# A change to a kernel

A Trainium2 kernel in Tile for eight cores. Each change is traced through the code before it is run; then its result is given, and at the end why.

## The inputs

From the reference program:

~~~python
D_MODEL = 1024
BATCH = 1
SEQ = 1024
DEPTH = 2
CTX_LEN = 256
GRID_W = 64
HGRN_HEADS = 8
HGRN_HEAD_DIM = D_MODEL // HGRN_HEADS
CHUNK = 64
CONV_WIDTH = 3
FFN_HIDDEN = ((8 * D_MODEL + 3 * 256 - 1) // (3 * 256)) * 256
N_HGRN_LAYERS = (DEPTH + 1) // 2
N_CONV_LAYERS = DEPTH // 2
N_MOD = 6
EPS = 1e-6
F_FLOOR = 1e-6
kernel_name = "hybrid_hgrn2_shortconv_dit_trunk"
_drawn_inputs = setup_float32
def setup_float32(seed: int = 0) -> dict:
    key = jax.random.key(0)
    ks = jax.random.split(key, 16)
    d = D_MODEL
    def nrm(k, shape, scale):
        return scale * jax.random.normal(k, shape, jnp.float32)
    return {
        "x": nrm(ks[0], (BATCH, SEQ, d), 1.0),
        "c": nrm(ks[1], (BATCH, d), 1.0),
        "ctx": nrm(ks[2], (BATCH, CTX_LEN, d), 1.0),
        "c_ctx": nrm(ks[3], (d,), 1.0),
        "ada_w": nrm(ks[4], (DEPTH, d, N_MOD * d), 0.5 * d ** -0.5),
        "ada_b": nrm(ks[5], (DEPTH, N_MOD * d), 0.01),
        "norm_w": 1.0 + nrm(ks[6], (DEPTH, 4, d), 0.05),
        "hgrn_w_in": nrm(ks[7], (N_HGRN_LAYERS, d, 5 * d), d ** -0.5),
        "hgrn_w_out": nrm(ks[8], (N_HGRN_LAYERS, d, d), d ** -0.5),
        "hgrn_gnorm": 1.0 + nrm(ks[9], (N_HGRN_LAYERS, HGRN_HEAD_DIM), 0.05),
        "hgrn_lb": 1.0 + nrm(ks[10], (N_HGRN_LAYERS, HGRN_HEADS * HGRN_HEAD_DIM), 0.5),
        "conv_w_in": nrm(ks[11], (N_CONV_LAYERS, d, 3 * d), d ** -0.5),
        "conv_w": nrm(ks[12], (N_CONV_LAYERS, CONV_WIDTH, d), CONV_WIDTH ** -0.5),
        "conv_w_out": nrm(ks[13], (N_CONV_LAYERS, d, d), d ** -0.5),
        "ffn_w_in": nrm(ks[14], (DEPTH, d, 2 * FFN_HIDDEN), d ** -0.5),
        "ffn_w_out": nrm(ks[15], (DEPTH, FFN_HIDDEN, d), FFN_HIDDEN ** -0.5),
    }
def setup_float32(seed=0):
    import zlib
    import numpy as np
    out = dict(_drawn_inputs(seed))
    spreads = {}
    factors = {'ctx': 37.297, 'c_ctx': 26.881, 'hgrn_gnorm': 8.731}
    for name, (base, spread) in spreads.items():
        noise = np.random.default_rng([zlib.crc32(name.encode()), seed]).standard_normal(out[name].shape)
        drawn = base * np.exp(spread * noise) if base else spread * noise
        out[name] = __import__('jax').numpy.asarray(drawn.astype(out[name].dtype))
    for name, factor in factors.items():
        out[name] = (out[name] * factor).astype(out[name].dtype)
    return out
def setup_inputs():
    return {k: jnp.asarray(v).astype(jnp.bfloat16) for k, v in setup_float32(0).items()}
~~~

## The kernel

This version passes the check below. Parts that the changes do not touch are left out, as marked.

~~~python
import numpy as np
import ml_dtypes
import concourse.bass as bass
import concourse.tile as tile
from concourse import mybir
from concourse.masks import make_identity
from concourse.libnrt import PhysicalAddress, get_dma_mask_from_physical
A = mybir.AluOpType
AF = mybir.ActivationFunctionType
F32 = mybir.dt.float32
BF = mybir.dt.bfloat16
I32 = mybir.dt.int32
U8 = mybir.dt.uint8
ALL = [list(range(8))]
PSUM = bass.MemoryType.PSUM
EPS = 1e-6
def input_shard_spec():
    return {
        "ffn_w_out": (None, "hbm", None),
        "conv_w_out": (None, "hbm", None),
        "conv_w": (None, None, "hbm"),
    }
def kernel(tc, ins, outs):
# ... lines 24 to 32 left out
    pid = nc.sync.partition_id()
    par = pid % 2
    V, ACT, PE, PL = nc.vector, nc.scalar, nc.tensor, nc.gpsimd
    pc = tc.alloc_tile_pool(name="pc", bufs=1)
    pH = tc.alloc_tile_pool(name="pH", bufs=1, side="right")
    pA = tc.alloc_tile_pool(name="pA", bufs=1, side="right")
    a2a = pc.tile([128, 8, 128], BF, name="a2a")
    G1 = pc.tile([128, 8, 2, 2], F32, name="G1")
    G2 = pc.tile([128, 8, 10], F32, name="G2")
    hcs = [[pc.tile([128, 2, 8, 64], BF, name=f"hc{s}{h}") for h in range(2)] for s in range(3)]
    yrs = [[[pc.tile([128, 4, 64], BF, name=f"yr{s}{h}{k}") for k in range(2)] for h in range(2)] for s in range(3)]
    hx = [pA.tile([128, 8, 4, 160], BF, name=f"hx{k}") for k in range(2)]
    wf = pc.tile([128, 8, 1024], BF, name="wf")
    barG = pc.tile([128, 8, 1], F32, name="barG")
    shared = [a2a[:], G1[:], G2[:], hx[0][:], hx[1][:]] + [t[:, 1] for p in hcs for t in p] + [t[:] for p in yrs for q in p for t in q] + [wf[:], barG[:]]
    ident = pc.tile([128, 128], BF, name="ident")
    make_identity(nc, ident[:])
    mask = pH.tile([128, 5, 256], U8, name="mask")
    dmask = pH.tile([128, 256], BF, name="dmask")
    ones = pc.tile([128, 128], BF, name="ones")
    V.memset(ones[:], 1.0)
    with tc.collective(replica_groups=ALL, shared_outs=shared, sems=30) as cc:
        semi = iter(range(30))
        def p2p(dst, src, acq):
            s = cc.sems[next(semi)]
            for arm in tc.SwitchCoreId([mybir.EngineType.Pool], n=128):
                me = arm.pa
                peer = PhysicalAddress(me.node_id, me.rid, me.pnc ^ 1)
                m = get_dma_mask_from_physical(me.phys, peer.phys)
                cc.remote_dma(dst, src, remote_sem=s, pid=peer.pnc, routing_id=peer.rid, dma_engine_mask=m)
            cc.wait_inc(s, 16, acquire=[acq])
        def newton(pool, ss, shape, n, tag):
            m = pool.tile(shape, F32, name=tag + "m", tag=tag + "m")
            V.tensor_scalar(m[:], ss, 1.0 / n, EPS, A.mult, A.add)
            t = pool.tile(shape, F32, name=tag + "t", tag=tag + "t")
            y = pool.tile(shape, F32, name=tag + "y", tag=tag + "y")
            V.tensor_scalar(y[:].bitcast(I32), m[:].bitcast(I32), -0.5, 0x5f3759df, A.mult, A.add)
            for _ in range(2):
                V.scalar_tensor_tensor(t[:], y[:], -0.5, y[:], A.mult, A.mult)
                V.tensor_tensor(t[:], t[:], m[:], A.mult)
                V.scalar_tensor_tensor(y[:], t[:], 1.5, y[:], A.add, A.mult)
            return y
        ps = tc.alloc_tile_pool(name="ps1", bufs=1, space=PSUM)
        def mmt():
            return ps.tile([128, 512], F32, name="mm", tag="mm", bufs=3)
        def sct(n=64):
            return ps.tile([128, 8, n], F32, name="sc", tag="sc", bufs=2)
        def tpt():
            return ps.tile([128, 1024], BF, name="tp", tag="tp", bufs=3)
        DEPTH = 3
        issued = []
        hold = []
        ET = mybir.EngineType
        ms = tc.manual_schedule(engines={ET.PE, ET.Activation, ET.DVE, ET.Pool})
        ms.__enter__()
        def dma(out, in_):
            i = nc.sync.dma_start(out, in_)
            i = getattr(i, "ins", i)
            if hold:
                tc.add_manual_dep(i, hold.pop().name, mybir.DependencyInfo(
                    mybir.DependencyClass.Sync, mybir.DependencyReason.DATA), reason="after the gather is ready")
            if len(issued) >= DEPTH:
                tc.add_manual_dep(i, issued[-DEPTH].name, mybir.DependencyInfo(
                    mybir.DependencyClass.Sync, mybir.DependencyReason.DATA), reason="pace")
            issued.append(i)
        pdma = nc.gpsimd.dma_start
        sdma = nc.sync.dma_start
        cr = pA.tile([16, 128], BF, name="cr")
        sdma(cr[0:8, :], ins["c"][0].rearrange("(j p) -> j p", p=128))
        sdma(cr[8:16, :], ins["c_ctx"][:].rearrange("(j p) -> j p", p=128))
        xown = pH.tile([128, 1024], BF, name="xown")
        sdma(xown[:], ins["x"][0, bass.ds(pid * 128, 128), :])
        cown = pA.tile([32, 1024], BF, name="cown")
        sdma(cown[:], ins["ctx"][0, bass.ds(pid * 32, 32), :])
        ada0 = pA.tile([128, 8, 256], BF, name="ada0", tag="adc", bufs=2)
        adaw = [ins["ada_w"][l].rearrange("(j p) f -> p j f", p=128) for l in range(2)]
        sdma(ada0[:], adaw[0][:, :, bass.ds(pid * 256, 256)])
        nwr = pA.tile([64, 128], BF, name="nwr")
        pdma(nwr[:], ins["norm_w"].rearrange("l n (j p) -> (l n j) p", p=128))
        abr = pA.tile([96, 128], BF, name="abr")
        pdma(abr[:], ins["ada_b"].rearrange("l (j p) -> (l j) p", p=128))
        W = [pA.tile([128, 8, 128], BF, name=f"W{t}") for t in range(5)]
        win = ins["hgrn_w_in"][0].rearrange("(j p) f -> p j f", p=128)
        for t in (2, 0, 3):
            dma(W[t][:], win[:, :, bass.ds(t * 1024 + pid * 128, 128)])
        cvr = pA.tile([13, 128], BF, name="cvr")
# ... lines 119 to 122 left out
        def fin_load(l, q, pool, tag):
            t = pool.tile([128, 4, 2, 1408], BF, name=f"fi{l}{q}", tag=tag)
            w = ins["ffn_w_in"][l].rearrange("(j p) f -> p j f", p=128)
            for j in range(4):
                for g in range(2):
                    dma(t[:, j, g, :], w[:, 4 * q + j, bass.ds(par * 1408 + g * 2816, 1408)])
            return t
        def ffn_out_load(l, pool, tag):
            t = pool.tile([128, 11, 1024], BF, name=f"fo{l}", tag=tag)
            w = ins["ffn_w_out"][l].rearrange("(j p) f -> p j f", p=128)
            for k in range(0, 11, 2):
                dma(t[:, k:min(11, k + 2), :], w[:, k:min(11, k + 2), :])
            return t
        tp = tpt()
        PE.transpose(tp[:, 0:16], cr[:, :], ident[0:16, 0:16])
        csig = pA.tile([128, 16], F32, name="csig")
        ACT.activation(csig[:], tp[:, 0:16], AF.Sigmoid)
        scT = pA.tile([128, 2, 8], BF, name="scT")
        V.tensor_tensor(scT[:].rearrange("p a b -> p (a b)"), tp[:, 0:16], csig[:], A.mult)
        ssx = pA.tile([128, 2], F32, name="ssx")
        V.memset(ssx[:], 1.0)
        xn = pA.tile([128, 1024], BF, name="xn")
        cn = pA.tile([32, 1024], BF, name="cn")
        ACT.activation(xn[:], xown[:], AF.Square, accum_out=ssx[:, 0:1])
        V.scalar_tensor_tensor(cn[:], cown[:], 1.0, cown[:], A.mult, A.mult, accum_out=ssx[0:32, 1:2])
        mp = mmt()
        for blk in range(2):
# ... lines 150 to 152 left out
        m1 = pA.tile([128, 2, 2], F32, name="m1")
        V.tensor_copy(m1[:].rearrange("p a b -> p (a b)"), mp[:, 0:4])
        s = cc.sems[next(semi)]
        inc = cc.remote_dma_broadcast_einops(G1[:], m1[:], remote_sem=s, repeat="R p a b -> S p R a b")
        cc.wait_inc(s, inc, acquire=[G1[:]])
        r = newton(pA, ssx[:], [128, 2], 1024.0, "nx")
        V.tensor_scalar(xn[:], xown[:], r[:, 0:1], None, A.mult)
        V.tensor_scalar(cn[:], cown[:], r[0:32, 1:2], None, A.mult)
        tp = tpt()
        PE.transpose(tp[:, 0:64], nwr[:, :], ident[0:64, 0:64])
        PE.transpose(tp[:, 64:160], abr[:, :], ident[0:96, 0:96])
        tx = tpt()
        tcx = tpt()
# ... lines 166 to 169 left out
        cst = pc.tile([128, 160], F32, name="cst")
        V.tensor_copy(cst[:], tp[:, 0:160])
        nw = cst[:, 0:64].rearrange("p (l n j) -> p l n j", l=2, n=4)
        ab = cst[:, 64:160]
        mod1 = pH.tile([128, 2, 16], F32, name="mod1")
        aS = pH.tile([128, 2, 8], F32, name="aS")
        for c in range(2):
            V.tensor_tensor(mod1[:, c, :], G1[:].rearrange("p r a b -> p (r a) b")[:, :, c], ab[:, 0:16], A.add)
        for c in range(2):
            V.scalar_tensor_tensor(aS[:, c, :], mod1[:, c, 8:16], 1.0, nw[:, 0, 0, :], A.add, A.mult)
        ho = [pA.tile([128, 4, 160], BF, name=f"ho{k}") for k in range(2)]
        for k in range(2):
            for j4 in range(4):
                j = 4 * k + j4
                last = V.tensor_scalar(ho[k][:, j4, 32:160], tx[:, j * 128:(j + 1) * 128], aS[:, 0, j:j + 1],
                                       mod1[:, 0, j:j + 1], A.mult, A.add)
                ACT.activation(ho[k][:, j4, 0:32], tcx[:, j * 32:(j + 1) * 32], AF.Identity, bias=mod1[:, 1, j:j + 1],
                               scale=aS[:, 1, j:j + 1])
            s = cc.sems[next(semi)]
            inc = cc.remote_dma_broadcast_einops(hx[k][:], ho[k][:], remote_sem=s, repeat="R p a b -> S p R a b")
            cc.wait_inc(s, inc, acquire=[hx[k][:]])
        hold.append(getattr(last, "ins", last))
        for t in (1, 4):
            dma(W[t][:], win[:, :, bass.ds(t * 1024 + pid * 128, 128)])
        adc = []
        for q in range(5):
            t = pA.tile([128, 8, 256], BF, name=f"adc{q}", tag="adc", bufs=2)
            if q < 2:
                dma(t[:], adaw[0][:, :, bass.ds(pid * 512 + 2048 + 256 * q, 256)])
            else:
                dma(t[:], adaw[1][:, :, bass.ds(pid * 768 + 256 * (q - 2), 256)])
            adc.append(t)
        wout = wf
        wo_d = ins["hgrn_w_out"][0].rearrange("(j p) f -> p j f", p=128)
        for q in range(4):
            dma(wout[:, 2 * q:2 * q + 2, :], wo_d[:, 2 * q:2 * q + 2, :])
        f0in = [fin_load(0, q, pc, f"fA{q}") for q in range(2)]
        F = [pH.tile([128, 1280], F32, name=f"F{d}") for d in range(2)]
        K = [pH.tile([128, 1280], BF, name=f"K{d}") for d in range(2)]
        Q = [pH.tile([128, 1024], BF, name=f"Q{d}") for d in range(2)]
        q0 = pH.tile([128, 1024], BF, name="q0")
        vt = pH.tile([128, 10, 128], BF, name="vt")
        gs = pH.tile([128, 8, 128], BF, name="gs")
        hcx = pA.tile([128, 8, 256], BF, name="hcx")
        for k in range(2):
            PL.tensor_copy(hcx[:, 4 * k:4 * k + 4, :].rearrange("p j (r t) -> p j r t", r=8),
                           hx[k][:, :, :, 0:32].rearrange("p r j t -> p j r t"))
        def tok(j, n):
            return hcx[:, j, :] if n == 0 else hx[j // 4][:, 4 * n - 4:4 * n, j % 4, 32:160]
        def tchunk(j, i):
            return hcx[:, j, i * 128:(i + 1) * 128] if i < 2 else hx[j // 4][:, i - 2, j % 4, 32:160]
        def proj_mm(p, t, n, j0, j1):
            for j in range(j0, j1):
                PE.matmul(p[:, 0:256] if n == 0 else p[:], W[t][:, j, :], tok(j, n), start=(j == 0), stop=(j == 7))
        cols = [(0, 256), (256, 768), (768, 1280)]
        def gate_evac(p, d, n):
            lo, hi = cols[n]
            ACT.activation(F[d][:, lo:hi], p[:, 0:hi - lo], AF.Sigmoid)
            ACT.activation(K[d][:, lo:hi], p[:, 0:hi - lo], AF.Sigmoid, scale=-1.0)
            V.tensor_scalar(F[d][:, lo:hi], F[d][:, lo:hi], 1e-6, None, A.max)
        def qmul(d, n):
            V.tensor_tensor(Q[d][:, 512 * n:512 * n + 512], q0[:, 512 * n:512 * n + 512],
                            F[d][:, 256 + 512 * n:768 + 512 * n], A.mult)
        P = pH.tile([128, 8, 128], BF, name="P")
        Pc = pH.tile([128, 256], BF, name="Pc")
        Pd = pH.tile([128, 256], BF, name="Pd")
        T = [F[d][:, 256:] for d in range(2)]
        RC = [pH.tile([128, 256], F32, name=f"RC{d}") for d in range(2)]
        one1 = pH.tile([128, 1], F32, name="one1")
        V.memset(one1[:], 1.0)
        KTc = [pH.tile([128, 2, 128], BF, name=f"KTc{d}") for d in range(2)]
        KTx = [F[d][:, 256:768].bitcast(BF).rearrange("p (a b) -> p a b", a=8) for d in range(2)]
        S0 = [pH.tile([128, 128], F32, name=f"S0{d}") for d in range(2)]
        def blocks(lhs, rhs, view=None):
            t = sct(32)
            for c in range(8):
                for q in range(4):
                    o = c * 128 + q * 32
                    ov, rv = t[q * 32:(q + 1) * 32, c, :], rhs[:, o:o + 32]
                    if view is not None:
                        ov, rv = view(ov), view(rv)
                    PE.matmul(ov, lhs[:, 256 + o:256 + o + 32], rv, start=True, stop=True)
            return t[:].rearrange("p a b -> p (a b)")
        def diag(d):
            t = blocks(K[d], q0)
            if d == 0:
                ACT.activation(Pc[:], t, AF.Copy)
            else:
                V.tensor_tensor(Pd[:], t, dmask[:], A.mult)
        def level(d, l):
            b = 1 << l
            def vw(a, k=1 - d):
                return a.rearrange("p (n two b) -> p n two b", two=2, b=b)[:, :, k, :]
# ... lines 263 to 283 left out
            tn = pH.tile([128, n], F32, name=f"T{l}{d}", tag=f"T{l % 2}{d}")
# ... lines 285 to 294 left out
        def ctx_scan(d):
            if d == 0:
                V.tensor_tensor_scan(RC[0][:, ::-1], F[0][:, 255::-1], one1[:].to_broadcast([128, 256]), 1.0, A.mult, A.mult)
                V.tensor_tensor(K[0][:, 0:255], K[0][:, 0:255], RC[0][:, 1:256], A.mult)
            else:
                V.tensor_tensor_scan(RC[1][:], F[1][:, 0:256], one1[:].to_broadcast([128, 256]), 1.0, A.mult, A.mult)
                V.tensor_tensor(K[1][:, 1:256], K[1][:, 1:256], RC[1][:, 0:255], A.mult)
        def ctx_state(d):
            tp = tpt()
            for i in range(2):
                PE.transpose(tp[:, i * 128:(i + 1) * 128], K[d][:, i * 128:(i + 1) * 128], ident[:])
            ACT.activation(KTc[d][:].rearrange("p a b -> p (a b)"), tp[:, 0:256], AF.Copy)
            p = mmt()
            for i in range(2):
                PE.matmul(p[:, 0:128], KTc[d][:, i, :], vt[:, i, :], start=(i == 0), stop=(i == 1))
            ACT.activation(S0[d][:], p[:, 0:128], AF.Copy)
        m2 = pH.tile([128, 10], F32, name="m2")
        xres = pc.tile([128, 8, 128], F32, name="xres")
        cst2 = pc.tile([128, 13], F32, name="cst2")
        def fillers():
            for i0 in (0, 4, 8):
                n = min(4, 10 - i0)
                p = mmt()
                for i in range(n):
                    for j in range(8):
                        PE.matmul(p[:, i * 128:(i + 1) * 128], tchunk(j, i0 + i), W[1][:, j, :],
                                  start=(j == 0), stop=(j == 7))
                    if i == n - 1:
                        ACT.activation(vt[:, i0:i0 + n, :].rearrange("p a b -> p (a b)"), p[:, 0:n * 128], AF.Copy)
                    yield
            for i0 in (0, 4):
                p = mmt()
                for i in range(4):
                    for j in range(8):
                        PE.matmul(p[:, i * 128:(i + 1) * 128], tchunk(j, 2 + i0 + i), W[4][:, j, :],
                                  start=(j == 0), stop=(j == 7))
                    if i == 3:
                        sg = pA.tile([128, 512], BF, name="sgq", tag="sgq", bufs=2)
                        ACT.activation(sg[:], p[:], AF.Sigmoid)
                        V.tensor_tensor(gs[:, i0:i0 + 4, :].rearrange("p a b -> p (a b)"), p[:], sg[:], A.mult)
                    yield
            mp = mmt()
            for blk in range(10):
                for j in range(8):
                    w = adc[blk // 2][:, j, (blk % 2) * 128:(blk % 2) * 128 + 128]
                    PE.matmul(mp[:, blk:blk + 1], w, scT[:, 0, j:j + 1], start=(j == 0), stop=(j == 7))
                if blk % 2:
                    if blk == 9:
                        ACT.activation(m2[:], mp[:, 0:10], AF.Copy)
                    yield
            tp = tpt()
            for j in range(8):
                PE.transpose(tp[:, j * 128:(j + 1) * 128], xown[:, j * 128:(j + 1) * 128], ident[:])
            ACT.activation(xres[:].rearrange("p a b -> p (a b)"), tp[:], AF.Copy)
            yield
            tp = tpt()
            PE.transpose(tp[:, 0:13], cvr[:, :], ident[0:13, 0:13])
            ACT.activation(cst2[:], tp[:, 0:13], AF.Copy)
            yield
        fillg = fillers()
        def fill(n):
            for _ in range(n):
                next(fillg, None)
        pz = [mmt() for _ in range(3)]
        pq = [sct()[:].rearrange("p a b -> p (a b)") for _ in range(2)]
        for n in (1, 2):
# ... lines 361 to 365 left out
        proj_mm(pq[0], 0, 1, 4, 8)
        ACT.activation(q0[:, 0:512], pq[0], AF.Copy, scale=128.0 ** -0.5)
        qmul(0, 0)
        proj_mm(pz[2], 2, 2, 4, 8)
# ... lines 370 to 420 left out
        for q in range(4):
            ACT.activation(P[q * 32:(q + 1) * 32, :, q * 32:(q + 1) * 32], Pcv[q * 32:(q + 1) * 32], AF.Copy)
        fill(20)
        level(1, 6)
        s = cc.sems[next(semi)]
        inc = cc.remote_dma_broadcast_einops(G2[:], m2[:], remote_sem=s, repeat="R p a -> S p R a")
        cc.wait_inc(s, inc, acquire=[G2[:]])
        pA.release()
        pB = tc.alloc_tile_pool(name="pB", bufs=1, reuse_waits="tile")
        f0out = ffn_out_load(0, pB, "f0out")
        dS = []
        for d in range(2):
            tp = tpt()
            for i in range(8):
                PE.transpose(tp[:, i * 128:(i + 1) * 128], K[d][:, 256 + i * 128:256 + (i + 1) * 128], ident[:])
            fl = KTx[d].rearrange("p a b -> p (a b)")
            ACT.activation(fl[:, 0:512], tp[:, 0:512], AF.Copy)
            V.tensor_copy(fl[:, 512:1024], tp[:, 512:1024])
            orders = list(range(7)) if d == 0 else list(range(7, 0, -1))
            two = [mmt(), mmt()] if d == 0 else [sct()[:].rearrange("p a b -> p (a b)") for _ in range(2)]
            dS.append({})
            for k, c in enumerate(orders):
                o = two[k // 4][:, (k % 4) * 128:(k % 4) * 128 + 128]
                PE.matmul(o, KTx[d][:, c, :], vt[:, c + 2, :], start=True, stop=True)
                dS[d][c] = o
        Sb = [[None] * 8, [None] * 8]
        S = [S0[0], S0[1]]
        for k in range(8):
            for d in range(2):
                c = k if d == 0 else 7 - k
                sb = pH.tile([128, 128], BF, name=f"Sb{d}{c}")
# ... lines 452 to 456 left out
                if k < 7:
                    Sn = pH.tile([128, 128], F32, name=f"S{d}", tag=f"S{d}", bufs=3)
# ... lines 459 to 462 left out
        sso = pH.tile([128, 8], F32, name="sso")
        junk3 = pH.tile([128, 128], BF, name="junk3")
# ... lines 465 to 493 left out
        inc = cc.remote_dma_broadcast_einops(a2a[:], ogT[:], remote_sem=s, rearrange="R p S f -> S p R f")
        cc.wait_inc(s, inc, acquire=[a2a[:]])
        ms.__exit__(None, None, None)
        mL0 = pc.tile([128, 4, 8], F32, name="mL0")
        mL1 = pc.tile([128, 6, 8], F32, name="mL1")
# ... lines 499 to 503 left out
        spec = [(mL0[:, 0], nw[:, 0, 1], nw[:, 0, 2], mL0[:, 2], mL0[:, 1]),
                (mL0[:, 3], nw[:, 0, 3], nw[:, 1, 0], mL1[:, 1], mL1[:, 0]),
                (mL1[:, 2], nw[:, 1, 1], nw[:, 1, 2], mL1[:, 4], mL1[:, 3]),
                (mL1[:, 5], nw[:, 1, 3], None, None, None)]
        for k, (g, n1, n2, sc, sh) in enumerate(spec):
            gw = pc.tile([128, 8], F32, name=f"gw{k}")
            V.tensor_tensor(gw[:], g, n1, A.mult)
            av = None
            if n2 is not None:
                av = pc.tile([128, 8], F32, name=f"av{k}")
                V.scalar_tensor_tensor(av[:], sc, 1.0, n2, A.add, A.mult)
            seq.append((gw, av, sh))
        ps.release()
        pH.release()
        pD = tc.alloc_tile_pool(name="pD", bufs=1, side="right", reuse_waits="tile")
        ps = tc.alloc_tile_pool(name="ps2", bufs=1, space=PSUM)
        cwin = pD.tile([128, 8, 3, 512], BF, name="cwin")
        cw = ins["conv_w_in"][0].rearrange("(j p) f -> p j f", p=128)
        for g in range(3):
            for q in range(2):
                dma(cwin[:, 4 * q:4 * q + 4, g, :], cw[:, 4 * q:4 * q + 4, bass.ds(g * 1024 + par * 512, 512)])
        cwo = pD.tile([128, 4, 1024], BF, name="cwo")
        cwo_d = ins["conv_w_out"][0].rearrange("(j p) f -> p j f", p=128)
        for q in range(2):
            dma(cwo[:, 2 * q:2 * q + 2, :], cwo_d[:, 2 * q:2 * q + 2, :])
        f1in = [fin_load(1, 0, pB, "f1in0")]
        xf = pD.tile([128, 1024], BF, name="xf")
        def ypt():
            return [ps.tile([128, 4, 2, 64], F32, name="y", tag="y", bufs=4) for _ in range(2)]
        def act_t(name, dt=F32):
            return pD.tile([128, 8, 64], dt, name=name, tag=name, bufs=2)
        def bc(v):
            return v.unsqueeze(2).to_broadcast([128, 8, 64])
        def rms(srcs, tag):
            sq = act_t("sq", BF)
            st = ps.tile([128, 64], F32, name="st", tag="st", bufs=2)
            n = 8 // len(srcs)
            for k, src in enumerate(srcs):
                ACT.activation(sq[:, k * n:(k + 1) * n], src, AF.Square)
                for j in range(k * n, k * n + n):
                    PE.matmul(st[:], ones[:], sq[:, j, :], start=(j == 0), stop=(j == 7))
            return newton(pD, st[:], [128, 64], 1024.0, tag)
        def chain(h, stage, ys):
            gw, av, sh = seq[stage]
            xr = xres[:, :, h * 64:(h + 1) * 64]
            yg = act_t("yg")
            E = V if stage == 0 else PL
            for k in range(2):
                E.tensor_tensor(yg[:, 4 * k:4 * k + 4], ys[k], gw[:, 4 * k:4 * k + 4].unsqueeze(2).to_broadcast([128, 4, 64]), A.mult)
            r = rms(ys, f"na{h}")
            V.tensor_tensor(yg[:], yg[:], r[:].unsqueeze(1).to_broadcast([128, 8, 64]), A.mult)
            if stage == 3:
                xo = act_t("xa", BF)
                V.tensor_tensor(xo[:], xr, yg[:], A.add)
                tp = ps.tile([128, 1024], BF, name="tpf", tag="st", bufs=2)
                hp = slice(h * 64, h * 64 + 64)
                for j in range(8):
                    PE.transpose(tp[hp, j * 128:(j + 1) * 128], xo[:, j, :], ident[:])
                ACT.activation(xf[hp, 0:512], tp[hp, 0:512], AF.Copy)
                V.tensor_copy(xf[hp, 512:1024], tp[hp, 512:1024])
                s = cc.sems[next(semi)]
                inc = cc.remote_dma_broadcast_einops(wf[hp], xf[hp], remote_sem=s, repeat="R p f -> S p R f")
                cc.wait_inc(s, inc, acquire=[wf[hp]])
                nc.sync.dma_start(outs[0][0].rearrange("(r h p) f -> h p r f", h=2, p=64)[h], wf[hp])
                return
            V.tensor_tensor(xr, xr, yg[:], A.add)
            t = act_t("xa", BF)
            PL.tensor_tensor(t[:], xr, bc(av[:]), A.mult)
            r = rms([xr], f"nb{h}")
            V.tensor_tensor(t[:], t[:], r[:].unsqueeze(1).to_broadcast([128, 8, 64]), A.mult)
            hc = hcs[stage][h]
            V.tensor_tensor(hc[:, 0], t[:], bc(sh), A.add)
            p2p(hc[:, 1], hc[:, 0], hc[:, 1])
        def outproj(h, stage, wo_t, at, n):
            yp = ypt()
            ysum = act_t("ysum")
            for k in range(2):
                for j in range(4):
                    for i in range(n):
                        jo = 4 * k + j
                        PE.matmul(yp[k][:, j].rearrange("p a b -> p (a b)"), wo_t[:, i, jo * 128:(jo + 1) * 128], at[:, i, :],
                                  start=(i == 0), stop=(i == n - 1))
                ys = pD.tile([128, 4, 64], BF, name="ys", tag="ys", bufs=4)
                ACT.activation(ys[:], yp[k][:, :, 1, :], AF.Copy)
                yr = yrs[stage][h][k]
                p2p(yr[:], ys[:], yr[:])
            for k in range(2):
                V.tensor_tensor(ysum[:, 4 * k:4 * k + 4], yp[k][:, :, 0, :], yrs[stage][h][k][:], A.add)
            return [ysum[:, 0:4], ysum[:, 4:8]]
        def ffn(h, stage, win_t, wo_t):
            hc = hcs[stage][h]
            at = pD.tile([128, 11, 128], BF, name="at", tag="at", bufs=2)
            for i in range(11):
                p = ps.tile([128, 2, 128], F32, name="f1", tag="f1", bufs=2)
                for g in range(2):
                    for j in range(8):
                        PE.matmul(p[:, g, :].rearrange("p (a b) -> p a b", a=2), win_t[j // 4][:, j % 4, g, i * 128:(i + 1) * 128],
                                  hc[:, :, j, :], start=(j == 0), stop=(j == 7))
                sg = pD.tile([128, 128], BF, name="sg", tag="sg", bufs=2)
                ACT.activation(sg[:], p[:, 0, :], AF.Silu)
                V.tensor_tensor(at[:, i, :], sg[:], p[:, 1, :], A.mult)
            return outproj(h, stage, wo_t, at, 11)
        us = []
        for k in range(2):
            u = pD.tile([128, 2, 66], F32, name=f"u{k}")
            V.memset(u[:], 0.0)
            us.append(u)
        def conv(h, stage):
            hc = hcs[stage][h]
            at = pD.tile([128, 4, 128], BF, name="ac", tag="at", bufs=2)
            for i in range(4):
                p = ps.tile([128, 3, 2, 64], F32, name="f1", tag="f1", bufs=2)
                for g in range(3):
                    for j in range(8):
                        PE.matmul(p[:, g], cwin[:, j, g, i * 128:(i + 1) * 128],
                                  hc[:, :, j, :], start=(j == 0), stop=(j == 7))
                cs = pD.tile([128, 2, 64], F32, name="cs", tag="cs", bufs=2)
                ACT.activation(cs[:], p[:, 1], AF.Copy)
                u = us[i % 2]
                V.tensor_tensor(u[:, :, 1:65], cs[:], p[:, 2], A.mult)
                t = pD.tile([128, 2, 64], F32, name="ctmp", tag="ctmp", bufs=2)
                ACT.activation(t[:], u[:, :, 0:64], AF.Copy, scale=cvw[:, 0, i:i + 1])
                V.scalar_tensor_tensor(t[:], u[:, :, 1:65], cvw[:, 1, i:i + 1], t[:], A.mult, A.add)
                V.scalar_tensor_tensor(t[:], u[:, :, 2:66], cvw[:, 2, i:i + 1], t[:], A.mult, A.add)
                V.tensor_tensor(at[:, i, :].rearrange("p (a b) -> p a b", a=2), t[:], p[:, 0], A.mult)
            return outproj(h, stage, cwo, at, 4)
        yp = ypt()
        for h in range(2):
            for jo in range(8):
                for e in range(8):
                    PE.matmul(yp[jo // 4][:, jo % 4, h], wout[:, e, jo * 128:(jo + 1) * 128], a2a[:, e, h * 64:h * 64 + 64],
                              start=(e == 0), stop=(e == 7))
        bar = pD.tile([128, 1], F32, name="bar")
        with tc.manual_schedule(engines={ET.DVE, ET.Activation}):
            chain(0, 0, [yp[0][:, :, 0, :], yp[1][:, :, 0, :]])
            ACT.activation(bar[:], yp[1][:, 3, 1, 63:64], AF.Copy)
            chain(1, 0, [yp[0][:, :, 1, :], yp[1][:, :, 1, :]])
        s = cc.sems[next(semi)]
        inc = cc.remote_dma_broadcast_einops(barG[:], bar[:], remote_sem=s, repeat="R p a -> S p R a")
        cc.wait_inc(s, inc, acquire=[barG[:], wf[:]])
        for stage in range(1, 4):
            for h in range(2):
                if stage == 1:
                    ys = ffn(h, 0, f0in, f0out)
                elif stage == 2:
                    ys = conv(h, 1)
                else:
                    if h == 0:
                        f1in.append(fin_load(1, 1, pc, "fA0"))
                        f1out = ffn_out_load(1, pc, "fA1")
                    ys = ffn(h, 2, f1in, f1out)
                chain(h, stage, ys)
        ps.release()
        pD.release()
        pB.release()
    pc.release()
~~~

## The check

Each version is built for the chip and then run in the instruction-level simulator with its race detector on. The run must end, and the outputs must be finite and agree with the reference within bounds. A version can fail by a data race, a semaphore race, a deadlock, NaN or inf, wrong values, a read of memory that it has not written, or a refusal by the build. The simulator fills memory that was never written with NaN and refuses most reads of bytes that still belong to an earlier tile. Tile gives a tile its slot at its first write; tiles of one tag take their slots in the order in which the code first writes them, while other ready work may be reordered; a deadlock over slots is found when the kernel is built. The race detector takes semaphore waits and drains, with what follows from them, as order. Queue order serves between TensorE's matmuls and transposes, except in the row-tile case below; on another engine it does not order a compute instruction's write after an earlier compute instruction's read, whatever the distance. It also counts as data races, when nothing orders them, two engines on one PSUM bank and 32-partition quadrant, reads included; two matmuls from different row tiles of one tiling mode into one bank and quadrant; and two Pool instructions in which different Q7 cores both read or both write the same 16 partitions, the cores being counted from each operand's start partition. A wait on an engine's compute instruction covers its earlier compute instructions. Most reads of SBUF or PSUM bytes last written under another tensor's name are refused, padding included.

## Change 1, to the kernel above

~~~diff
--- before.py
+++ after.py
@@ -88,7 +88,7 @@
         def dma(out, in_):
             i = nc.sync.dma_start(out, in_)
             i = getattr(i, "ins", i)
-            if hold:
+            while hold:
                 tc.add_manual_dep(i, hold.pop().name, mybir.DependencyInfo(
                     mybir.DependencyClass.Sync, mybir.DependencyReason.DATA), reason="after the gather is ready")
             if len(issued) >= DEPTH:
@@ -189,21 +189,102 @@
             inc = cc.remote_dma_broadcast_einops(hx[k][:], ho[k][:], remote_sem=s, repeat="R p a b -> S p R a b")
             cc.wait_inc(s, inc, acquire=[hx[k][:]])
         hold.append(getattr(last, "ins", last))
-        for t in (1, 4):
-            dma(W[t][:], win[:, :, bass.ds(t * 1024 + pid * 128, 128)])
+        dma(W[1][:], win[:, :, bass.ds(1 * 1024 + pid * 128, 128)])
         adc = []
-        for q in range(5):
+        def adc_load(q):
             t = pA.tile([128, 8, 256], BF, name=f"adc{q}", tag="adc", bufs=2)
             if q < 2:
                 dma(t[:], adaw[0][:, :, bass.ds(pid * 512 + 2048 + 256 * q, 256)])
             else:
                 dma(t[:], adaw[1][:, :, bass.ds(pid * 768 + 256 * (q - 2), 256)])
             adc.append(t)
+        adc_load(0)
+        adc_load(1)
+        dma(W[4][:], win[:, :, bass.ds(4 * 1024 + pid * 128, 128)])
+        def fin_load(l, q, pool, tag):
+            t = pool.tile([128, 4, 2, 1408], BF, name=f"fi{l}{q}", tag=tag)
+            w = ins["ffn_w_in"][l].rearrange("(j p) f -> p j f", p=128)
+            for j in range(4):
+                for g in range(2):
+                    dma(t[:, j, g, :], w[:, 4 * q + j, bass.ds(par * 1408 + g * 2816, 1408)])
+            return t
+        def ffn_out_load(l, pool, tag):
+            t = pool.tile([128, 11, 1024], BF, name=f"fo{l}", tag=tag)
+            w = ins["ffn_w_out"][l].rearrange("(j p) f -> p j f", p=128)
+            for k in range(0, 11, 2):
+                dma(t[:, k:min(11, k + 2), :], w[:, k:min(11, k + 2), :])
+            return t
+        tp = tpt()
+        PE.transpose(tp[:, 0:16], cr[:, :], ident[0:16, 0:16])
+        csig = pA.tile([128, 16], F32, name="csig")
+        ACT.activation(csig[:], tp[:, 0:16], AF.Sigmoid)
+        scT = pA.tile([128, 2, 8], BF, name="scT")
+        V.tensor_tensor(scT[:].rearrange("p a b -> p (a b)"), tp[:, 0:16], csig[:], A.mult)
+        ssx = pA.tile([128, 2], F32, name="ssx")
+        V.memset(ssx[:], 1.0)
+        xn = pA.tile([128, 1024], BF, name="xn")
+        cn = pA.tile([32, 1024], BF, name="cn")
+        ACT.activation(xn[:], xown[:], AF.Square, accum_out=ssx[:, 0:1])
+        V.scalar_tensor_tensor(cn[:], cown[:], 1.0, cown[:], A.mult, A.mult, accum_out=ssx[0:32, 1:2])
+        mp = mmt()
+        for blk in range(2):
+            for j in range(8):
+                PE.matmul(mp[:, blk * 2:blk * 2 + 2], ada0[:, j, blk * 128:(blk + 1) * 128], scT[:, :, j],
+                          start=(j == 0), stop=(j == 7))
+        m1 = pA.tile([128, 2, 2], F32, name="m1")
+        V.tensor_copy(m1[:].rearrange("p a b -> p (a b)"), mp[:, 0:4])
+        s = cc.sems[next(semi)]
+        inc = cc.remote_dma_broadcast_einops(G1[:], m1[:], remote_sem=s, repeat="R p a b -> S p R a b")
+        cc.wait_inc(s, inc, acquire=[G1[:]])
+        r = newton(pA, ssx[:], [128, 2], 1024.0, "nx")
+        V.tensor_scalar(xn[:], xown[:], r[:, 0:1], None, A.mult)
+        V.tensor_scalar(cn[:], cown[:], r[0:32, 1:2], None, A.mult)
+        tp = tpt()
+        PE.transpose(tp[:, 0:64], nwr[:, :], ident[0:64, 0:64])
+        PE.transpose(tp[:, 64:160], abr[:, :], ident[0:96, 0:96])
+        tx = tpt()
+        tcx = tpt()
+        for j in range(8):
+            PE.transpose(tx[:, j * 128:(j + 1) * 128], xn[:, j * 128:(j + 1) * 128], ident[:])
+        for j in range(8):
+            PE.transpose(tcx[:, j * 32:(j + 1) * 32], cn[:, j * 128:(j + 1) * 128], ident[0:32, 0:32])
+        cst = pc.tile([128, 160], F32, name="cst")
+        V.tensor_copy(cst[:], tp[:, 0:160])
+        nw = cst[:, 0:64].rearrange("p (l n j) -> p l n j", l=2, n=4)
+        ab = cst[:, 64:160]
+        mod1 = pH.tile([128, 2, 16], F32, name="mod1")
+        aS = pH.tile([128, 2, 8], F32, name="aS")
+        for c in range(2):
+            V.tensor_tensor(mod1[:, c, :], G1[:].rearrange("p r a b -> p (r a) b")[:, :, c], ab[:, 0:16], A.add)
+        for c in range(2):
+            V.scalar_tensor_tensor(aS[:, c, :], mod1[:, c, 8:16], 1.0, nw[:, 0, 0, :], A.add, A.mult)
+        ho = [pA.tile([128, 4, 160], BF, name=f"ho{k}") for k in range(2)]
+        for k in range(2):
+            for j4 in range(4):
+                j = 4 * k + j4
+                last = V.tensor_scalar(ho[k][:, j4, 32:160], tx[:, j * 128:(j + 1) * 128], aS[:, 0, j:j + 1],
+                                       mod1[:, 0, j:j + 1], A.mult, A.add)
+                ACT.activation(ho[k][:, j4, 0:32], tcx[:, j * 32:(j + 1) * 32], AF.Identity, bias=mod1[:, 1, j:j + 1],
+                               scale=aS[:, 1, j:j + 1])
+            s = cc.sems[next(semi)]
+            inc = cc.remote_dma_broadcast_einops(hx[k][:], ho[k][:], remote_sem=s, repeat="R p a b -> S p R a b")
+            cc.wait_inc(s, inc, acquire=[hx[k][:]])
+        hold.append(getattr(last, "ins", last))
+        dma(W[1][:], win[:, :, bass.ds(1 * 1024 + pid * 128, 128)])
+        adc = []
+        def adc_load(q):
+            t = pA.tile([128, 8, 256], BF, name=f"adc{q}", tag="adc", bufs=2)
+            if q < 2:
+                dma(t[:], adaw[0][:, :, bass.ds(pid * 512 + 2048 + 256 * q, 256)])
+            else:
+                dma(t[:], adaw[1][:, :, bass.ds(pid * 768 + 256 * (q - 2), 256)])
+            adc.append(t)
+        adc_load(0)
+        adc_load(1)
+        dma(W[4][:], win[:, :, bass.ds(4 * 1024 + pid * 128, 128)])
         wout = wf
         wo_d = ins["hgrn_w_out"][0].rearrange("(j p) f -> p j f", p=128)
-        for q in range(4):
-            dma(wout[:, 2 * q:2 * q + 2, :], wo_d[:, 2 * q:2 * q + 2, :])
-        f0in = [fin_load(0, q, pc, f"fA{q}") for q in range(2)]
+        f0in = [fin_load(0, 0, pc, "fA0")]
         F = [pH.tile([128, 1280], F32, name=f"F{d}") for d in range(2)]
         K = [pH.tile([128, 1280], BF, name=f"K{d}") for d in range(2)]
         Q = [pH.tile([128, 1024], BF, name=f"Q{d}") for d in range(2)]
@@ -311,37 +392,43 @@
         m2 = pH.tile([128, 10], F32, name="m2")
         xres = pc.tile([128, 8, 128], F32, name="xres")
         cst2 = pc.tile([128, 13], F32, name="cst2")
-        def fillers():
-            for i0 in (0, 4, 8):
-                n = min(4, 10 - i0)
-                p = mmt()
-                for i in range(n):
-                    for j in range(8):
-                        PE.matmul(p[:, i * 128:(i + 1) * 128], tchunk(j, i0 + i), W[1][:, j, :],
-                                  start=(j == 0), stop=(j == 7))
-                    if i == n - 1:
-                        ACT.activation(vt[:, i0:i0 + n, :].rearrange("p a b -> p (a b)"), p[:, 0:n * 128], AF.Copy)
-                    yield
-            for i0 in (0, 4):
-                p = mmt()
-                for i in range(4):
-                    for j in range(8):
-                        PE.matmul(p[:, i * 128:(i + 1) * 128], tchunk(j, 2 + i0 + i), W[4][:, j, :],
-                                  start=(j == 0), stop=(j == 7))
-                    if i == 3:
-                        sg = pA.tile([128, 512], BF, name="sgq", tag="sgq", bufs=2)
-                        ACT.activation(sg[:], p[:], AF.Sigmoid)
-                        V.tensor_tensor(gs[:, i0:i0 + 4, :].rearrange("p a b -> p (a b)"), p[:], sg[:], A.mult)
-                    yield
-            mp = mmt()
-            for blk in range(10):
+        def fill_v(i0):
+            n = min(4, 10 - i0)
+            p = mmt()
+            for i in range(n):
                 for j in range(8):
-                    w = adc[blk // 2][:, j, (blk % 2) * 128:(blk % 2) * 128 + 128]
-                    PE.matmul(mp[:, blk:blk + 1], w, scT[:, 0, j:j + 1], start=(j == 0), stop=(j == 7))
-                if blk % 2:
-                    if blk == 9:
-                        ACT.activation(m2[:], mp[:, 0:10], AF.Copy)
-                    yield
+                    PE.matmul(p[:, i * 128:(i + 1) * 128], tchunk(j, i0 + i), W[1][:, j, :],
+                              start=(j == 0), stop=(j == 7))
+                if i == n - 1:
+                    ACT.activation(vt[:, i0:i0 + n, :].rearrange("p a b -> p (a b)"), p[:, 0:n * 128], AF.Copy)
+                yield
+        def fill_g(i0):
+            p = mmt()
+            for i in range(4):
+                for j in range(8):
+                    PE.matmul(p[:, i * 128:(i + 1) * 128], tchunk(j, 2 + i0 + i), W[4][:, j, :],
+                              start=(j == 0), stop=(j == 7))
+                if i == 3:
+                    sg = pA.tile([128, 512], BF, name="sgq", tag="sgq", bufs=2)
+                    ACT.activation(sg[:], p[:], AF.Sigmoid)
+                    V.tensor_tensor(gs[:, i0:i0 + 4, :].rearrange("p a b -> p (a b)"), p[:], sg[:], A.mult)
+                yield
+        def fill_m(q):
+            p = mmt()
+            for i in range(2):
+                for j in range(8):
+                    PE.matmul(p[:, i:i + 1], adc[q][:, j, i * 128:i * 128 + 128], scT[:, 0, j:j + 1],
+                              start=(j == 0), stop=(j == 7))
+            ACT.activation(m2[:, 2 * q:2 * q + 2], p[:, 0:2], AF.Copy)
+            if q < 3:
+                adc_load(q + 2)
+            if q == 1:
+                f0in.append(fin_load(0, 1, pc, "fA1"))
+            if q == 2:
+                for k in range(4):
+                    dma(wout[:, 2 * k:2 * k + 2, :], wo_d[:, 2 * k:2 * k + 2, :])
+            yield
+        def fill_x():
             tp = tpt()
             for j in range(8):
                 PE.transpose(tp[:, j * 128:(j + 1) * 128], xown[:, j * 128:(j + 1) * 128], ident[:])
@@ -351,6 +438,18 @@
             PE.transpose(tp[:, 0:13], cvr[:, :], ident[0:13, 0:13])
             ACT.activation(cst2[:], tp[:, 0:13], AF.Copy)
             yield
+        def fillers():
+            yield from fill_v(0)
+            yield from fill_m(0)
+            yield from fill_v(4)
+            yield from fill_m(1)
+            yield from fill_v(8)
+            yield from fill_g(0)
+            yield from fill_m(2)
+            yield from fill_g(4)
+            yield from fill_m(3)
+            yield from fill_x()
+            yield from fill_m(4)
         fillg = fillers()
         def fill(n):
             for _ in range(n):
@@ -428,6 +527,7 @@
         pA.release()
         pB = tc.alloc_tile_pool(name="pB", bufs=1, reuse_waits="tile")
         f0out = ffn_out_load(0, pB, "f0out")
+        f1in = []
         dS = []
         for d in range(2):
             tp = tpt()
@@ -518,25 +618,27 @@
         pD = tc.alloc_tile_pool(name="pD", bufs=1, side="right", reuse_waits="tile")
         ps = tc.alloc_tile_pool(name="ps2", bufs=1, space=PSUM)
         cwin = pD.tile([128, 8, 3, 512], BF, name="cwin")
-        cw = ins["conv_w_in"][0].rearrange("(j p) f -> p j f", p=128)
-        for g in range(3):
-            for q in range(2):
-                dma(cwin[:, 4 * q:4 * q + 4, g, :], cw[:, 4 * q:4 * q + 4, bass.ds(g * 1024 + par * 512, 512)])
         cwo = pD.tile([128, 4, 1024], BF, name="cwo")
-        cwo_d = ins["conv_w_out"][0].rearrange("(j p) f -> p j f", p=128)
-        for q in range(2):
-            dma(cwo[:, 2 * q:2 * q + 2, :], cwo_d[:, 2 * q:2 * q + 2, :])
-        f1in = [fin_load(1, 0, pB, "f1in0")]
+        def conv_load():
+            cw = ins["conv_w_in"][0].rearrange("(j p) f -> p j f", p=128)
+            for g in range(3):
+                for q in range(4):
+                    dma(cwin[:, 2 * q:2 * q + 2, g, :], cw[:, 2 * q:2 * q + 2, bass.ds(g * 1024 + par * 512, 512)])
+            cwo_d = ins["conv_w_out"][0].rearrange("(j p) f -> p j f", p=128)
+            for q in range(4):
+                dma(cwo[:, q, :], cwo_d[:, q, :])
         xf = pD.tile([128, 1024], BF, name="xf")
         def ypt():
             return [ps.tile([128, 4, 2, 64], F32, name="y", tag="y", bufs=4) for _ in range(2)]
+        def raw(i):
+            return getattr(i, "ins", i)
         def act_t(name, dt=F32):
             return pD.tile([128, 8, 64], dt, name=name, tag=name, bufs=2)
         def bc(v):
             return v.unsqueeze(2).to_broadcast([128, 8, 64])
         def rms(srcs, tag):
             sq = act_t("sq", BF)
-            st = ps.tile([128, 64], F32, name="st", tag="st", bufs=2)
+            st = ps.tile([128, 64], F32, name="st", tag="st", bufs=1)
             n = 8 // len(srcs)
             for k, src in enumerate(srcs):
                 ACT.activation(sq[:, k * n:(k + 1) * n], src, AF.Square)
@@ -555,7 +657,7 @@
             if stage == 3:
                 xo = act_t("xa", BF)
                 V.tensor_tensor(xo[:], xr, yg[:], A.add)
-                tp = ps.tile([128, 1024], BF, name="tpf", tag="st", bufs=2)
+                tp = ps.tile([128, 1024], BF, name="tpf", tag="st", bufs=1)
                 hp = slice(h * 64, h * 64 + 64)
                 for j in range(8):
                     PE.transpose(tp[hp, j * 128:(j + 1) * 128], xo[:, j, :], ident[:])
@@ -588,21 +690,28 @@
                 yr = yrs[stage][h][k]
                 p2p(yr[:], ys[:], yr[:])
             for k in range(2):
-                V.tensor_tensor(ysum[:, 4 * k:4 * k + 4], yp[k][:, :, 0, :], yrs[stage][h][k][:], A.add)
+                ad = V.tensor_tensor(ysum[:, 4 * k:4 * k + 4], yp[k][:, :, 0, :], yrs[stage][h][k][:], A.add)
+            if stage == 0 and h == 1:
+                hold.append(raw(ad))
+                f1in.append(fin_load(1, 1, pc, "fA0"))
             return [ysum[:, 0:4], ysum[:, 4:8]]
         def ffn(h, stage, win_t, wo_t):
             hc = hcs[stage][h]
             at = pD.tile([128, 11, 128], BF, name="at", tag="at", bufs=2)
             for i in range(11):
-                p = ps.tile([128, 2, 128], F32, name="f1", tag="f1", bufs=2)
+                p = ps.tile([128, 2, 128], F32, name="f1", tag="f1", bufs=3)
                 for g in range(2):
                     for j in range(8):
                         PE.matmul(p[:, g, :].rearrange("p (a b) -> p a b", a=2), win_t[j // 4][:, j % 4, g, i * 128:(i + 1) * 128],
                                   hc[:, :, j, :], start=(j == 0), stop=(j == 7))
                 sg = pD.tile([128, 128], BF, name="sg", tag="sg", bufs=2)
-                ACT.activation(sg[:], p[:, 0, :], AF.Silu)
+                sl = ACT.activation(sg[:], p[:, 0, :], AF.Silu)
+                if stage == 0 and h == 0 and i == 1:
+                    hold.append(raw(sl))
+                    conv_load()
                 V.tensor_tensor(at[:, i, :], sg[:], p[:, 1, :], A.mult)
             return outproj(h, stage, wo_t, at, 11)
+        f1out = []
         us = []
         for k in range(2):
             u = pD.tile([128, 2, 66], F32, name=f"u{k}")
@@ -612,13 +721,16 @@
             hc = hcs[stage][h]
             at = pD.tile([128, 4, 128], BF, name="ac", tag="at", bufs=2)
             for i in range(4):
-                p = ps.tile([128, 3, 2, 64], F32, name="f1", tag="f1", bufs=2)
+                p = ps.tile([128, 3, 2, 64], F32, name="f1", tag="f1", bufs=3)
                 for g in range(3):
                     for j in range(8):
                         PE.matmul(p[:, g], cwin[:, j, g, i * 128:(i + 1) * 128],
                                   hc[:, :, j, :], start=(j == 0), stop=(j == 7))
                 cs = pD.tile([128, 2, 64], F32, name="cs", tag="cs", bufs=2)
-                ACT.activation(cs[:], p[:, 1], AF.Copy)
+                cp = ACT.activation(cs[:], p[:, 1], AF.Copy)
+                if h == 1 and i == 0:
+                    hold.append(raw(cp))
+                    f1out.append(ffn_out_load(1, pc, "fA1"))
                 u = us[i % 2]
                 V.tensor_tensor(u[:, :, 1:65], cs[:], p[:, 2], A.mult)
                 t = pD.tile([128, 2, 64], F32, name="ctmp", tag="ctmp", bufs=2)
@@ -627,17 +739,20 @@
                 V.scalar_tensor_tensor(t[:], u[:, :, 2:66], cvw[:, 2, i:i + 1], t[:], A.mult, A.add)
                 V.tensor_tensor(at[:, i, :].rearrange("p (a b) -> p a b", a=2), t[:], p[:, 0], A.mult)
             return outproj(h, stage, cwo, at, 4)
-        yp = ypt()
+        yps = [ypt(), ypt()]
         for h in range(2):
             for jo in range(8):
                 for e in range(8):
-                    PE.matmul(yp[jo // 4][:, jo % 4, h], wout[:, e, jo * 128:(jo + 1) * 128], a2a[:, e, h * 64:h * 64 + 64],
-                              start=(e == 0), stop=(e == 7))
+                    i = PE.matmul(yps[h][jo // 4][:, jo % 4, 0], wout[:, e, jo * 128:(jo + 1) * 128], a2a[:, e, h * 64:h * 64 + 64],
+                                  start=(e == 0), stop=(e == 7))
+                    if h == 0 and jo == 0 and e == 0:
+                        hold.append(raw(i))
+        f1in.append(fin_load(1, 0, pB, "f1in0"))
         bar = pD.tile([128, 1], F32, name="bar")
         with tc.manual_schedule(engines={ET.DVE, ET.Activation}):
-            chain(0, 0, [yp[0][:, :, 0, :], yp[1][:, :, 0, :]])
-            ACT.activation(bar[:], yp[1][:, 3, 1, 63:64], AF.Copy)
-            chain(1, 0, [yp[0][:, :, 1, :], yp[1][:, :, 1, :]])
+            chain(0, 0, [yps[0][k][:, :, 0, :] for k in range(2)])
+            ACT.activation(bar[:], yps[1][1][:, 3, 0, 63:64], AF.Copy)
+            chain(1, 0, [yps[1][k][:, :, 0, :] for k in range(2)])
         s = cc.sems[next(semi)]
         inc = cc.remote_dma_broadcast_einops(barG[:], bar[:], remote_sem=s, repeat="R p a -> S p R a")
         cc.wait_inc(s, inc, acquire=[barG[:], wf[:]])
@@ -648,10 +763,7 @@
                 elif stage == 2:
                     ys = conv(h, 1)
                 else:
-                    if h == 0:
-                        f1in.append(fin_load(1, 1, pc, "fA0"))
-                        f1out = ffn_out_load(1, pc, "fA1")
-                    ys = ffn(h, 2, f1in, f1out)
+                    ys = ffn(h, 2, f1in, f1out[0])
                 chain(h, stage, ys)
         ps.release()
         pD.release()
~~~

### Trace

1. Hunks in order.
 - `dma`: `if hold` becomes `while hold`.
 - Prologue: W[1], adc0, adc1 and W[4] are loaded. Then `fin_load`, `ffn_out_load` and the stretch from `tp = tpt()` to `hold.append` appear a second time, with new tiles of old names and a second send into G1, hx0 and hx1. Then W[1], adc0, adc1 and W[4] are loaded again; only fA0 is loaded here.
 - Fillers become `fill_v/g/m/x`; adc2 to adc4, fA1 and wf load inside `fill_m`.
 - `f1in = []`; conv loads become `conv_load`; `st` goes 2 to 1 buf, `f1` 2 to 3.
 - `outproj`, `ffn` and `conv` gain held loads; `yps` is four y tiles; `f1out[0]`.

2. `while hold`: does any list grow past one? Each append (`last`, `last` again, the yps matmul, `sl`, `ad`, `cp`) is followed by a `dma` that empties it. Every held instruction is issued earlier in the code than its DMA. No backward edge.

3. Is a semaphore index missing? `sems=30`. Uses before: G1 1, hx 2, G2 1, a2a 1, barG 1, `p2p` in `chain` for stages 0 to 2 by two halves 6, `outproj` 3·2·2 = 12, final 2. That is 26. The repeat adds 3, giving 29, below 30, as far as printed lines show.

4. Do repeated names starve their slots? With one buf, the second `csig` waits for the first's release, after the first `scT` product; `scT` for the first `mp` matmuls; `xn` and `cn` for the first transposes; `cst` for the first `mod1`/`aS`; `mod1` and `aS` for the first `ho`; `ho0/1` and `m1` for their sends. All these users precede the second write in code, so PE, ACT, DVE and Pool in program order meet no cycle. `nw`, `ab`, `mod1` and `aS` are rebound to the second tiles before later uses.

5. PSUM `tp`, 3 bufs: tp1, tp2, tx, tcx, then tp1', tp2', tx', tcx'. tcx takes tp1's slot after `scT`. tp1' needs tp2 read by the `cst` copy, tp2' and tx' need the `ho` reads of tx and tcx. All are earlier on their engines. `mm`: mp, mp', then the `pz`; the second of these written waits for the copy of a mp. No cycle.

6. `adc`, 2 bufs: ada0, adc0, adc1, but ada0 is read again by the second `mp`. Can adc1 wait for ever? adc0 (first) has no reader, so its release follows its own DMA; a free slot comes from there. Even if adc1 took ada0's slot, the SP queue would wait only for the second `mp` matmuls, which need `cr` and ada0, loaded long before, and no DMA behind adc1. Second adc0 and adc1 follow, and the new `adc = []` leaves only them in the list. `adc_load` writes W-independent bytes. Closed.

7. The second G1 send: can core A overwrite core B's G1 while B still reads it for the first `mod1`? B's reads precede B's `ho` writes on DVE, by data. B sends `ho1` after those writes, and A meets `cc.wait_inc(s, inc, acquire=[hx[k][:]])` for hx1 only with all increments, B's among them. The second `remote_dma_broadcast_einops(G1[:], m1[:], ...)` comes after that wait in code. Pool is in `manual_schedule`, so a wait placed on Pool holds the send. That placement is not printed; the sends are on Pool in `p2p`, which fits. The same chain shows that A's first G1 bytes landed at B before B sent `ho`. This is the weakest link.

8. The second hx sends: does anyone read hx between the two gathers? `hcx` and `tok` come after. Write against write: A's second `ho` needs the second G1, which needs B's second send, which follows B's Pool waits on both first hx gathers, A's bytes included. Ordered. Are the sent values equal? Same inputs and same arithmetic, so yes.

9. Source reuse: m1' is written by DVE while the first send may still read m1? The first m1 is released only after all its accessors, the send among them, so the slot waits.

10. W[1] and W[4] are written twice by DMA into the same tile with identical bytes; the tile's write-after-write dependency gives the second a wait. First W[1] waits on the first `last`, second W[1] on the second; neither `last` needs a DMA queued behind it.

11. Fillers. Yields: 4+1+4+1+2+4+1+4+1+2+1 = 25; before 10+8+5+2 = 25. So whatever number of hidden fills plus `fill(20)` drained the old generator drains this one. First trip: `fill_v(0)` writes vt 0 to 3 in four yields, as before, for `ctx_state`. `fill_m(0)` reads adc0, then loads adc2; `fill_m(1)` loads adc3 and fA1; `fill_m(2)` loads adc4 and wf; `fill_m(4)` reads adc4. Five slices cover m2 columns 0 to 9 before the G2 send. vt 4 to 9 come one or two fills later; printed uses (`dS`) follow `fill(20)`. Hidden lines 370 to 420 might use them earlier; they are left out.

12. `fill_m` holds its `mm` tile across no yield before its evacuation, so it holds less than the old `mp`. `p[:, 0:2]` is written in full by two groups of closed accumulation; the second group's start clears bits, not data, by the Trainium skill's PSUM page, and the first is finished.

13. PSUM of `ps2`: y 4 banks, st 1, f1 3 (1 KiB or 1.5 KiB each, one bank). 8 of 8. With one `st`: inside one chain, newton reads st before the next rms needs its slot, since `xr` and `xo` depend on that newton's result. No cycle.

14. `yps`: 4 tiles fill the four y slots. Matmuls write index 0; chain reads `[:, :, 0, :]` only, so the unwritten half is untouched. `bar` reads `yps[1][1][:, 3, 0, 63:64]`, written by h=1, jo=7, the last group; matmuls complete in order per the TensorE page, so bar follows every read of wf. The later wf send is acquired through barG. The next `ypt` waits for `yps[0]`'s readers, which need nothing later.

15. Weights. f1in gets (1,0) first, then (1,1) after h=1's ffn, so `win_t[j // 4]` is right. fA0 is rewritten after both halves of stage 0 have read f0in[0]; fA1 at conv h=1, after f0in[1]'s readers. `cwin` and `cwo`: q = 0..3 with 2 rows each cover 8, cwo covers 4, traced before conv. The paced DMA order is f1in0, conv, fA0, fA1; each hold comes from work that needs only earlier loads. Sizes: fin 4·2·1408 = 11264 and fout 11·1024 = 11264 elements, equal.

16. Weighing: no certain fault appears. The odd repeated prologue is redundant but ordered. The riskiest new access is the second remote write of G1, closed by the hx1 `wait_inc` ahead of it on Pool; a race there is the main residual risk, then a slot surprise on `adc`. The forecast is a pass.

Verdict before the run: it passes the check (chance of passing: 70 in 100).

### Result

The version failed with a data race.

~~~text
concourse.bass_interp.WorkerRaceCondition: Worker process crashed during simulation: 1 (exit code 1), 2 (exit code 1), 3 (exit code 1), 4 (exit code 1), 5 (exit code 1), 6 (exit code 1), 7 (exit code 1), 8 (exit code 1)
Worker 1 raised bass_rust.RaceCondition: Multi-core race on G1_106: prior op issued by core 0, current op issued by core 3 (detected on core 0)
WRITE(G1_106) without proper synchronization with prior op READ(G1_106) which is core 0 DVE instruction #17, but this WRITE is only synchronized with core 0 DVE instructions through #5.
Prior Instruction I-244 : DVE TensorTensor wait:S[DVE_88]>=16 out=[dt.float32@mod1_242_set:[[32, 128], [1, 16]]] in=[dt.float32@G1_106_set:[[32, 128], [2, 16]], dt.float32@cst_240_set+64:[[160, 128], [1, 16]]] op=AluOpType.add  update:S[DVE_88]++1 layer=timed_kernel
Current Instruction I-307 :  PL RemoteDMABroadcastHostgenTriggerAnt wait:S[DVE_88]>=32 out=[dt.float32@G1_106_set:[[32, 128], [1, 32]]] in=[dt.float32@m1_305_set:[[4, 128], [1, 4]]] contiguous_bytes=16 remote_sem=104 remote_sem_name=collective_3_88 local_sem_update=SyncUpdate(sync_type='semaphore', id=131, ant_name='DMAHOSTGEN0_88', update_mode='sem-add-imm', update_value=16, update_reg=None) src_stride_d=0 src_stride_i=262144 src_stride_j=0 dst_stride_s=16 dst_stride_i=262144 dst_stride_j=0 dim_i=128 dim_j=1 dst_shared=False cce=0 cce_dtype=0 replica_group_size=8 port_peer_only=False  layer=t [cut]
Prior Instruction Traceback:
File "kernel.py", line 177, in kernel
V.tensor_tensor(mod1[:, c, :], G1[:].rearrange("p r a b -> p (r a) b")[:, :, c], ab[:, 0:16], A.add)
Current Instruction Traceback:
File "kernel.py", line 237, in kernel
inc = cc.remote_dma_broadcast_einops(G1[:], m1[:], remote_sem=s, repeat="R p a b -> S p R a b")
~~~

## Trying a fix

The message pairs a read of G1 by core 0's DVE instruction #17 (I-244, line 177, the first `mod1` add) with core 3's Pool broadcast into G1 (I-307, line 237), ordered only after core 0's DVE #5. The change pasted the prologue a second time, so G1 is sent twice. Step 7 rests on the hx1 `cc.wait_inc`, but that only declares a count: it holds later accesses of hx1 on its own core, not a send into G1. Core 3 may send m1 again while core 0 still reads the first G1. A repair can give each buffer one send, or acquire G1 through a signal sent after every core's reads. The second copy adds nothing, so it goes, with its likewise repeated sends into hx0 and hx1 and repeated loads of W[1], adc0, adc1 and W[4].

~~~diff
--- before.py
+++ after.py
@@ -121,85 +121,4 @@
         pdma(mask[:], mask_d[:, :, :])
         pdma(dmask[:], dmask_d[:, :])
-        def fin_load(l, q, pool, tag):
-            t = pool.tile([128, 4, 2, 1408], BF, name=f"fi{l}{q}", tag=tag)
-            w = ins["ffn_w_in"][l].rearrange("(j p) f -> p j f", p=128)
-            for j in range(4):
-                for g in range(2):
-                    dma(t[:, j, g, :], w[:, 4 * q + j, bass.ds(par * 1408 + g * 2816, 1408)])
-            return t
-        def ffn_out_load(l, pool, tag):
-            t = pool.tile([128, 11, 1024], BF, name=f"fo{l}", tag=tag)
-            w = ins["ffn_w_out"][l].rearrange("(j p) f -> p j f", p=128)
-            for k in range(0, 11, 2):
-                dma(t[:, k:min(11, k + 2), :], w[:, k:min(11, k + 2), :])
-            return t
-        tp = tpt()
-        PE.transpose(tp[:, 0:16], cr[:, :], ident[0:16, 0:16])
-        csig = pA.tile([128, 16], F32, name="csig")
-        ACT.activation(csig[:], tp[:, 0:16], AF.Sigmoid)
-        scT = pA.tile([128, 2, 8], BF, name="scT")
-        V.tensor_tensor(scT[:].rearrange("p a b -> p (a b)"), tp[:, 0:16], csig[:], A.mult)
-        ssx = pA.tile([128, 2], F32, name="ssx")
-        V.memset(ssx[:], 1.0)
-        xn = pA.tile([128, 1024], BF, name="xn")
-        cn = pA.tile([32, 1024], BF, name="cn")
-        ACT.activation(xn[:], xown[:], AF.Square, accum_out=ssx[:, 0:1])
-        V.scalar_tensor_tensor(cn[:], cown[:], 1.0, cown[:], A.mult, A.mult, accum_out=ssx[0:32, 1:2])
-        mp = mmt()
-        for blk in range(2):
-            for j in range(8):
-                PE.matmul(mp[:, blk * 2:blk * 2 + 2], ada0[:, j, blk * 128:(blk + 1) * 128], scT[:, :, j],
-                          start=(j == 0), stop=(j == 7))
-        m1 = pA.tile([128, 2, 2], F32, name="m1")
-        V.tensor_copy(m1[:].rearrange("p a b -> p (a b)"), mp[:, 0:4])
-        s = cc.sems[next(semi)]
-        inc = cc.remote_dma_broadcast_einops(G1[:], m1[:], remote_sem=s, repeat="R p a b -> S p R a b")
-        cc.wait_inc(s, inc, acquire=[G1[:]])
-        r = newton(pA, ssx[:], [128, 2], 1024.0, "nx")
-        V.tensor_scalar(xn[:], xown[:], r[:, 0:1], None, A.mult)
-        V.tensor_scalar(cn[:], cown[:], r[0:32, 1:2], None, A.mult)
-        tp = tpt()
-        PE.transpose(tp[:, 0:64], nwr[:, :], ident[0:64, 0:64])
-        PE.transpose(tp[:, 64:160], abr[:, :], ident[0:96, 0:96])
-        tx = tpt()
-        tcx = tpt()
-        for j in range(8):
-            PE.transpose(tx[:, j * 128:(j + 1) * 128], xn[:, j * 128:(j + 1) * 128], ident[:])
-        for j in range(8):
-            PE.transpose(tcx[:, j * 32:(j + 1) * 32], cn[:, j * 128:(j + 1) * 128], ident[0:32, 0:32])
-        cst = pc.tile([128, 160], F32, name="cst")
-        V.tensor_copy(cst[:], tp[:, 0:160])
-        nw = cst[:, 0:64].rearrange("p (l n j) -> p l n j", l=2, n=4)
-        ab = cst[:, 64:160]
-        mod1 = pH.tile([128, 2, 16], F32, name="mod1")
-        aS = pH.tile([128, 2, 8], F32, name="aS")
-        for c in range(2):
-            V.tensor_tensor(mod1[:, c, :], G1[:].rearrange("p r a b -> p (r a) b")[:, :, c], ab[:, 0:16], A.add)
-        for c in range(2):
-            V.scalar_tensor_tensor(aS[:, c, :], mod1[:, c, 8:16], 1.0, nw[:, 0, 0, :], A.add, A.mult)
-        ho = [pA.tile([128, 4, 160], BF, name=f"ho{k}") for k in range(2)]
-        for k in range(2):
-            for j4 in range(4):
-                j = 4 * k + j4
-                last = V.tensor_scalar(ho[k][:, j4, 32:160], tx[:, j * 128:(j + 1) * 128], aS[:, 0, j:j + 1],
-                                       mod1[:, 0, j:j + 1], A.mult, A.add)
-                ACT.activation(ho[k][:, j4, 0:32], tcx[:, j * 32:(j + 1) * 32], AF.Identity, bias=mod1[:, 1, j:j + 1],
-                               scale=aS[:, 1, j:j + 1])
-            s = cc.sems[next(semi)]
-            inc = cc.remote_dma_broadcast_einops(hx[k][:], ho[k][:], remote_sem=s, repeat="R p a b -> S p R a b")
-            cc.wait_inc(s, inc, acquire=[hx[k][:]])
-        hold.append(getattr(last, "ins", last))
-        dma(W[1][:], win[:, :, bass.ds(1 * 1024 + pid * 128, 128)])
-        adc = []
-        def adc_load(q):
-            t = pA.tile([128, 8, 256], BF, name=f"adc{q}", tag="adc", bufs=2)
-            if q < 2:
-                dma(t[:], adaw[0][:, :, bass.ds(pid * 512 + 2048 + 256 * q, 256)])
-            else:
-                dma(t[:], adaw[1][:, :, bass.ds(pid * 768 + 256 * (q - 2), 256)])
-            adc.append(t)
-        adc_load(0)
-        adc_load(1)
-        dma(W[4][:], win[:, :, bass.ds(4 * 1024 + pid * 128, 128)])
         def fin_load(l, q, pool, tag):
             t = pool.tile([128, 4, 2, 1408], BF, name=f"fi{l}{q}", tag=tag)
~~~

G1, hx0 and hx1 again receive one broadcast each, as in the passing kernel, so no remote write follows a peer's read of them. Semaphore uses fall from 29 to 26 of 30. The first copy still defines every name used later, and its adc loads stay. PSUM of ps2 stays at 8 banks. What remains is the risk that the new load order, the single `st` slot or the four y tiles hide a second fault. Chance of passing: 77 in 100.

The patched version passed the check.

The pass confirms that one push each into `G1`, `hx0` and `hx1` leaves no race that the detector reports (the patched version was not run on a chip). The patch cures the fault by removing the repeated push and adds no order. It gives up nothing of the new load order, the split fillers or the held loads. The printed code shows no other place to mend, and `while hold` was not tested alone.

## Why change 1 failed

The deciding rule is a settled fact of the tools: `cc.wait_inc` on one of `cc.sems` without `block_collective=True` executes nothing, and it makes this core's later accesses of the `acquire=` buffers wait, but not by itself a send into another buffer. Before the change each core pushed into `G1` once, so no peer's read had to be carried back to a sender.

On a chip only the checker objects: both `m1` come from unchanged `cr` and `ada0` by the same arithmetic, so the late push rewrites equal bytes (not run).

The trace in hindsight. Step 7 reached the right pair, called it the weakest link, and then closed it by assuming that the declared wait sits on Pool and holds the send. The first printed reader of `hx` is the `hcx` copy, after the second block, so no access carries the arrival of a peer's `ho` back to the sender before the second `G1` push.

Step 8 repeats the error with "B's Pool waits on both first hx gathers". Its order between the two `hx` pushes is not shown by that, and the patched version has one push into each. Its remark that the values are equal is right, and bears on the chip, not on the checker. Step 16 ranked this place first but again credited the declared wait. The count of 29 semaphores in step 3 and the bank count in step 13 hold.

To carry over. When a change pushes a second time into a shared buffer, find an executed wait that carries each peer's last read of it back to every sender; a `cc.wait_inc` on one of `cc.sems` without `block_collective=True`, acquiring another buffer, does not do so by itself, even when both sends carry equal bytes. It helps where this core accesses that buffer before the send and the send is ordered after that access.
